# A change to a kernel

A Trainium2 kernel in raw Bass. Each change is traced through the code before it is run; then its result is given, and at the end why.

## The inputs

From the reference program:

~~~python
D_MODEL = 1024
BATCH = 1
SEQ = 1024
DEPTH = 1
N_META = 16
HEAD_DIM = 64
CONF_HEADS = 8
SC_HEADS = 8
CONF_W = CONF_HEADS * HEAD_DIM
SC_W = SC_HEADS * HEAD_DIM
MIX_W = CONF_W + SC_W
PROJ_W = 2 * CONF_W + 3 * SC_W
CONF_KERNEL = 31
SC_KERNEL = 3
N_GROUPS = 4
EXPERTS_PER_GROUP = 8
N_EXPERTS = N_GROUPS * EXPERTS_PER_GROUP
TOP_K_EXPERT = 2
D_EXPERT = 512
MOE_BLOCK = 256
EPS = 1e-6
kernel_name = "hymba_conformer_shortconv_hier_moe"
_drawn_inputs = setup_inputs
def setup_inputs(seed: int = 0) -> dict:
    key = jax.random.key(seed)
    ks = jax.random.split(key, 20)
    f32 = jnp.float32
    nrm = lambda k, shape, scale: jax.random.normal(k, shape, f32) * scale
    return {
        "x": nrm(ks[0], (BATCH, SEQ, D_MODEL), 1.0),
        "meta_tokens": nrm(ks[1], (N_META, D_MODEL), 1.0),
        "norm_mix_g": 1.0 + nrm(ks[2], (DEPTH, D_MODEL), 0.02),
        "w_in": nrm(ks[3], (DEPTH, D_MODEL, PROJ_W), D_MODEL ** -0.5),
        "conf_dw_w": nrm(ks[4], (DEPTH, CONF_KERNEL, CONF_W), CONF_KERNEL ** -0.5),
        "conf_dw_b": nrm(ks[5], (DEPTH, CONF_W), 0.02),
        "conf_ln_g": 1.0 + nrm(ks[6], (DEPTH, CONF_W), 0.02),
        "conf_ln_b": nrm(ks[7], (DEPTH, CONF_W), 0.02),
        "sc_conv_w": nrm(ks[8], (DEPTH, SC_KERNEL, SC_W), SC_KERNEL ** -0.5),
        "w_out": nrm(ks[9], (DEPTH, MIX_W, D_MODEL), MIX_W ** -0.5),
        "norm_ffn_g": 1.0 + nrm(ks[10], (DEPTH, D_MODEL), 0.02),
        "w_router_group": nrm(ks[11], (DEPTH, D_MODEL, N_GROUPS), D_MODEL ** -0.5),
        "b_router_group": nrm(ks[12], (DEPTH, N_GROUPS), 0.01),
        "w_router_expert": nrm(ks[13], (DEPTH, D_MODEL, N_EXPERTS), D_MODEL ** -0.5),
        "b_router_expert": nrm(ks[14], (DEPTH, N_EXPERTS), 0.01),
        "w_exp_gate": nrm(ks[15], (DEPTH, N_EXPERTS, D_MODEL, D_EXPERT), D_MODEL ** -0.5),
        "w_exp_up": nrm(ks[16], (DEPTH, N_EXPERTS, D_MODEL, D_EXPERT), D_MODEL ** -0.5),
        "w_exp_down": nrm(ks[17], (DEPTH, N_EXPERTS, D_EXPERT, D_MODEL), D_EXPERT ** -0.5),
        "final_norm_g": 1.0 + nrm(ks[18], (D_MODEL,), 0.02),
    }
def setup_inputs(seed=0):
    import zlib
    import numpy as np
    out = dict(_drawn_inputs(seed))
    spreads = {}
    factors = {'conf_ln_g': 3.148,
     'conf_ln_b': 3.46,
     'norm_ffn_g': 2.668,
     'b_router_group': 5.206,
     'b_router_expert': 5.513,
     'final_norm_g': 2.913}
    for name, (base, spread) in spreads.items():
        noise = np.random.default_rng([zlib.crc32(name.encode()), seed]).standard_normal(out[name].shape)
        drawn = base * np.exp(spread * noise) if base else spread * noise
        out[name] = __import__('jax').numpy.asarray(drawn.astype(out[name].dtype))
    for name, factor in factors.items():
        out[name] = (out[name] * factor).astype(out[name].dtype)
    return out
~~~

## The kernel

This version passes the check below. Parts that the changes do not touch are left out, as marked.

~~~python
import concourse.bass as bass
from concourse import mybir
from concourse.alu_op_type import AluOpType as ALU
ACT = mybir.ActivationFunctionType
AX = mybir.AxisListType
F32 = mybir.dt.float32
F32R = mybir.dt.float32r
I32 = mybir.dt.int32
U32 = mybir.dt.uint32
P = 128
D = 1024
KD = D // P
META = 16
SEQ = 1024
NT = SEQ // P
TG = META + SEQ
CW = 512
NJ = CW // P
TAPS, STAPS = 31, 3
# ... lines 20 to 23 left out
NCH = TAPS + 3 + STAPS
CB, LG, LB, SW = TAPS, TAPS + 1, TAPS + 2, TAPS + 3
NG, NEG = 4, 8
NE = NG * NEG
NL = NG + NE
F = 512
# ... lines 30 to 36 stand in the diff
    def __init__(self, eng, sem):
        self.eng, self.sem, self.n, self.term = eng, sem, 0, None
    def value(self):
        return self.n if self.term is None else self.term + self.n
    def step(self, ins):
        ins.then_inc(self.sem, 1)
        self.n += 1
        self.eng.wait_ge(self.sem, self.value())
# ... lines 45 to 47 left out
    def end(self, trips):
        assert self.n - self.saved == self.per, (self.n - self.saved, self.per)
        self.n = self.saved + self.per * trips
        self.term = None
def trunk(nc, x, meta, w_in, chan, g_mix, w_out, g_ffn, w_rt, b_rt, w_gate, w_up, w_down, g_fin, out):
    hn_rows = nc.dram_tensor("hn_rows", (SEQ, D), F32).ap()
    y_rows = nc.dram_tensor("y_rows", (2 * SEQ, D), F32).ap()
    R1, R2, R3, R4, ST, SM = 0, 66560, 107520, 140288, 157056, 206208
    base0 = (nc.sbuf_base + 31) // 32 * 32
    def at(name, shape, dt, offset):
        return nc.alloc_sbuf_tensor_at(name, shape, dt, offset=base0 + offset)
# ... lines 59 to 73 left out
    mix = at("mix", [P, KD, SEQ], F32, R3)
    r = Bump(R3, R4)
    x_in = r("x_in", [P, 2, D])
    x_sc = r("x_sc", [P, 2, D])
    g_mix_b = r("g_mix_b", [P, D])
    r = Bump(R4, ST)
    a_buf = r("a_buf", [P, PAD + TG])
    cv = r("cv", [P, TG])
# ... lines 82 to 96 stand in the diff
    r = Bump(R4, ST)
    tri = r("tri", [P, P])
    ones = r("ones", [P, P])
# ... lines 100 to 105 left out
    asg_id = r("asg_id", [P, 2, NT])
    a1 = r("a1", [P, NT, NG, NEG])
    a2 = r("a2", [P, NT, NG, NEG])
    a12 = r("a12", [P, NT, NE])
    before = r("before", [P, NT + 1, NE])
    pos = r("pos", [P, NT, NE])
# ... lines 112 to 121 stand in the diff
    g_key = r("g_key", [P, NT, NG])
    sel = r("sel", [P, NT, NEG])
    sel2 = r("sel2", [P, NT, NEG])
    key = r("key", [P, NT, NEG])
    o1 = r("o1", [P, NT, NEG])
# ... lines 127 to 132 stand in the diff
    ro_i = r("ro_i", [P, 2, NT], I32)
    sl_f = r("sl_f", [P, 2, NT])
    ro_f = r("ro_f", [P, 2, NT])
    nblk = r("nblk", [P, NE])
# ... lines 137 to 144 left out
    gu_hi = at("gu_hi", [P, GUC, D], F32R, R1)
    gu_lo = at("gu_lo", [P, GUC, D], F32R, R1 + GUC * D * 4)
# ... lines 147 to 153 left out
    x_g = r("x_g", [P, D])
    y_sb = r("y_sb", [P, D])
    hid = r("hid", [P, F])
# ... lines 157 to 166 stand in the diff
    ones_cw = r("ones_cw", [P, P])
    chan_sb = r("chan_sb", [P, NJ * NCH])
    logit = r("logit", [P, NT, NL])
    w_rt_sb = r("w_rt_sb", [P, KD, NL])
    b_rt_b = r("b_rt_b", [P, NL])
    stat = r("stat", [P, 3, 32])
    eps = r("eps", [P, 1])
    gidx = r("gidx", [P, SLOTS], I32)
    sidx = r("sidx", [P, SLOTS], I32)
    wgt = r("wgt", [P, SLOTS])
    gidx_cur = r("gidx_cur", [P, 1], I32)
    sidx_cur = r("sidx_cur", [P, 1], I32)
    slot_tab = r("slot_tab", [1, 3 * SLOTS + 1], I32)
    ps = nc.alloc_psum_tensor("ps", [P, 8, 512], F32)
# ... lines 181 to 184 left out
    g3_in = sem("g3_in")
    x_full = [sem(f"x_full{i}") for i in range(2)]
    wi_full = [sem(f"wi_full{i}") for i in range(ROLES)]
    wo_full = [sem(f"wo_full{i}") for i in range(KD)]
    xr_full = [sem(f"xr_full{i}") for i in range(2)]
    hn_out = [sem(f"hn_out{i}") for i in range(2)]
    st_full = [sem(f"st_full{i}") for i in range(GUC + DNC)]
# ... lines 192 to 195 left out
    dve_own = sem("dve_own")
# ... lines 197 to 207 left out
    ev_dve = sem("ev_dve")
    conv_done = sem("conv_done")
    mean_done = sem("mean_done")
    cent_done = sem("cent_done")
    sq_done = sem("sq_done")
    var_done = sem("var_done")
    std_done = sem("std_done")
    nrm_done = sem("nrm_done")
    silu_done = sem("silu_done")
# ... lines 217 to 221 left out
    h_done = sem("h_done")
    hroot = sem("hroot")
    hn_done = sem("hn_done")
    hturned = sem("hturned")
    hnt_done = sem("hnt_done")
    rt_done = sem("rt_done")
    lg_done = sem("lg_done")
# ... lines 229 to 232 left out
    inv_in = sem("inv_in")
    inv_out = sem("inv_out")
# ... lines 235 to 237 left out
    gu_h = sem("gu_h")
    gu_l = sem("gu_l")
    dn_h = sem("dn_h")
    dn_l = sem("dn_l")
    gu_used = sem("gu_used")
    dn_used = sem("dn_used")
    idx_ok = sem("idx_ok")
# ... lines 245 to 248 left out
    xt_l = sem("xt_l")
# ... lines 250 to 253 left out
    ht_l = sem("ht_l")
    y_ev = sem("y_ev")
    y_out = sem("y_out")
    ys_full = [sem(f"ys_full{i}") for i in range(NT)]
    z_done = sem("z_done")
    froot = sem("froot")
    o_done = sem("o_done")
    o_out = [sem(f"o_out{i}") for i in range(2)]
    WO_SLOT = [5, 6, 7, 8, 9, 10, 11, 0]
# ... lines 263 to 268 stand in the diff
    block = block_cm.__enter__()
    @block.sync
    def _(sp):
# ... lines 272 to 274 left out
        sp.dma_start(g_mix_b[:], g_mix.partition_broadcast(P)).then_inc(param_in[0], 16)
        for q in (GL, UU):
            sp.dma_start(stage[:, q, :], w_in[q]).then_inc(wi_full[q], 16)
        sp.dma_start(chan_sb[:], chan).then_inc(param_in[1], 16)
        with sp.Fori(0, 3) as i:
            for half in range(2):
                sp.wait_ge(scaled, 2 * i + half + 1)
                sp.dma_start(x_in[:, half, :], x[bass.ds((2 * i + half + 1) * P, P), :]).then_inc(x_full[half], 16)
        sp.wait_ge(scaled, 7)
        sp.dma_start(x_in[:, 0, :], x[7 * P:8 * P, :]).then_inc(x_full[0], 16)
        for q in (CC, VV, BB):
            sp.dma_start(stage[:, q, :], w_in[q]).then_inc(wi_full[q], 16)
        for k in range(KD - 1):
            sp.dma_start(stage[:, WO_SLOT[k], :], w_out[k * P:(k + 1) * P, :]).then_inc(wo_full[k], 16)
        sp.dma_start(w_rt_sb[:], w_rt.rearrange("(k p) n -> p k n", p=P)).then_inc(param_in[2], 16)
        sp.dma_start(b_rt_b[:], b_rt.partition_broadcast(P)).then_inc(param_in[3], 16)
        with sp.Fori(0, NJ - 1) as j:
            for q in range(ROLES):
                sp.wait_ge(wi_l, ROLES * j + q + 1)
                sp.dma_start(stage[:, q, :], w_in[bass.ds(ROLES * j + ROLES + q, 1)].rearrange("a p n -> (a p) n")).then_inc(wi_full[q], 16)
        sp.wait_ge(wi_l, ROLES * NJ)
        sp.dma_start(stage[:, WO_SLOT[7], :], w_out[7 * P:8 * P, :]).then_inc(wo_full[7], 16)
        sp.wait_ge(proj, NJ * ROLES * 3)
        sp.dma_start(g_ffn_b[:], g_ffn.partition_broadcast(P)).then_inc(g2_in, 16)
        for t in range(2):
            sp.dma_start(x_res[:, t, :], x[t * P:(t + 1) * P, :]).then_inc(xr_full[t], 16)
        def load_expert(e, first, n, waits):
            for c in range(first, first + n):
                if waits is not None:
# ... lines 304 to 313 left out
                sp.dma_start(stage[:, c, :], ap).then_inc(st_full[c], 16)
        sp.wait_ge(wo_l, KD)
        load_expert(0, 0, GUC + DNC, None)
        with sp.Fori(0, 3) as i:
            for par in range(2):
                sp.wait_ge(hn_done, 2 * i + par + 1)
                sp.dma_start(hn_rows[bass.ds((2 * i + par) * P, P), :], hn[:, par, :]).then_inc(hn_out[par], 16)
                sp.dma_start(x_res[:, par, :], x[bass.ds((2 * i + par + 2) * P, P), :]).then_inc(xr_full[par], 16)
        for t in (6, 7):
            sp.wait_ge(hn_done, t + 1)
            sp.dma_start(hn_rows[t * P:(t + 1) * P, :], hn[:, t % 2, :]).then_inc(hn_out[t % 2], 16)
        load_expert(1, 0, GUC, (gu_l, 0))
        with sp.Fori(0, NE - 2) as e:
            load_expert(e + 2, 0, GUC, (gu_l, e * GUC + GUC))
# ... lines 328 to 343 stand in the diff
    def _(pool):
        own = Tally(pool, pool_own)
        nc.gpsimd.memset(x_in[:, 0, :], 0.0).then_inc(meta_zero, 1)
        own.step(nc.gpsimd.memset(ident[:], 0.0))
        nc.gpsimd.affine_select(out=ident[:], in_=ident[:], compare_op=ALU.not_equal, fill=1.0, base=0,
                                pattern=[[-1, P]], channel_multiplier=1).then_inc(consts, 1)
        nc.gpsimd.memset(ones_cw[:], 1.0 / CW).then_inc(consts, 1)
        for k in range(KD):
# ... lines 352 to 358 stand in the diff
                                pattern=[[1, P]], channel_multiplier=-1).then_inc(rconsts, 1)
        for ap, pattern, base, cm in (
                (iota_r[:], [[1, P]], 0, 0), (iota_s[:], [[1, SLOTS]], 0, 0), (part[:], [[0, 1]], 0, 1),
                (part1[:], [[0, 1]], 1, 1), (rev[:], [[-1, NEG]], NEG, 0), (thr[:], [[P, 7], [0, NE]], P, 0),
# ... lines 363 to 373 stand in the diff
        def gather(g, copies):
            if not isinstance(g, int) or g:
                pool.wait_ge(xt_done, g)
            nc.gpsimd.tensor_copy(gidx_cur[:], column(gidx, g)).then_inc(idx_ok, 1)
            pool.wait_ge(idx_ok, copies)
            nc.gpsimd.indirect_dma_start(out=x_g[:], out_offset=None, in_=hn_rows,
# ... lines 380 to 386 stand in the diff
            nc.gpsimd.indirect_dma_start(out=y_rows,
# ... lines 388 to 400 stand in the diff
        act.wait_ge(eps_ok, 1)
        def mean_root(src, junk_out, column, done):
            ssq = stat[:, 0, bass.ds(column, 1)] if not isinstance(column, int) else stat[:, 0, column:column + 1]
            rt = stat[:, 1, bass.ds(column, 1)] if not isinstance(column, int) else stat[:, 1, column:column + 1]
            own.step(nc.scalar.activation(junk_out, src, ACT.Square, accum_out=ssq))
            nc.scalar.activation(rt, ssq, ACT.Sqrt, bias=eps[:], scale=1.0 / D).then_inc(done, 1)
        def a0_root(n, half):
            if not isinstance(n, int) or n >= 2:
                act.wait_ge(turned, n - 1)
            act.wait_ge(x_full[half], 16 * ((n + (2 - half)) // 2) if isinstance(n, int) else n)
# ... lines 411 to 418 left out
        def wi_split(q, full):
            act.wait_ge(wi_full[q], full)
            nc.scalar.copy(wi_hi[:, q, :], stage[:, q, :]).then_inc(wi_h, 1)
# ... lines 422 to 442 left out
        def body_a(j, split_next):
            for b, (t0, n) in enumerate(BLK):
                act.wait_ge(proj, 15 * j + b + 1)
                nc.scalar.activation(sig[:, t0:t0 + n], ps[:, b, 0:n], ACT.Sigmoid).then_inc(ev_act, 1)
# ... lines 447 to 450 left out
            for b, (t0, n) in enumerate(BLK):
                act.wait_ge(proj, 15 * j + 6 + b + 1)
                nc.scalar.copy(c_sb[:, t0:t0 + n], ps[:, b, 0:n]).then_inc(ev_act, 1)
# ... lines 454 to 459 left out
        with act.Fori(0, NJ - 1) as j:
            body_a(j, True)
        body_a(NJ - 1, False)
        act.wait_ge(proj, NJ * 15)
# ... lines 464 to 529 stand in the diff
        act.wait_ge(exp_in, 2)
        nc.scalar.activation(vec[:, 5, :], vec[:, 4, :], ACT.Exp).then_inc(exp_out, 1)
        def gu_split(e1, c, used):
            if used is not None:
                act.wait_ge(gu_used, used + c + 1)
            act.wait_ge(st_full[c], e1 * 16 + 16)
            nc.scalar.copy(gu_hi[:, c, :], stage[:, c, :]).then_inc(gu_h, 1)
        def xt_copy(count):
            act.wait_ge(xt_done, count)
            for b in range(2):
                ins = nc.scalar.copy(xt_hi[:, 4 * b:4 * b + 4, :], ps[:, 4 + b, :].rearrange("p (k c) -> p k c", c=P))
# ... lines 541 to 551 stand in the diff
            ins.then_inc(y_ev, 1)
        act.wait_ge(op_done, NT)
# ... lines 554 to 560 stand in the diff
            beg = act.value_load(slot_tab[0:1, bass.ds(g + SLOTS, 1)], min_val=0, max_val=1) if not first_step else 1
            end = act.value_load(slot_tab[0:1, bass.ds(g + 2 * SLOTS, 1)] if not first_step else
                                 slot_tab[0:1, 2 * SLOTS:2 * SLOTS + 1], min_val=0, max_val=1)
            with act.If(end > 0):
# ... lines 565 to 568 left out
            with act.Else():
                if not first_step:
                    ht_copy(s)
                else:
                    act.wait_ge(gu_used, 1)
            act.wait_ge(gu_used, g * GUC + GUC)
            nc.scalar.activation(sil[:], ps[:, 0, :], ACT.Silu).then_inc(sil_done, 1)
            xt_copy(g + 2)
            def dn_split():
                for c in range(DNC):
                    if not first_step:
                        act.wait_ge(dn_used, s * DNC + c + 1)
                    act.wait_ge(st_full[GUC + c], e * 16 + 16)
                    nc.scalar.copy(dn_hi[:, c, :], stage[:, GUC + c, :]).then_inc(dn_h, 1)
            if first_step:
                dn_split()
# ... lines 585 to 601 stand in the diff
    def _(dve):
        own = Tally(dve, dve_own)
        v = nc.vector
        v.memset(eps[:], EPS).then_inc(eps_ok, 1)
        v.memset(a_buf[:, 0:PAD], 0.0).then_inc(ev_dve, 3)
        def a0_scale(n, half):
# ... lines 608 to 610 left out
            v.scalar_tensor_tensor(out=x_sc[:, half, :], in0=x_in[:, half, :], scalar=col(2), in1=g_mix_b[:],
                                   op0=ALU.mult, op1=ALU.mult).then_inc(scaled, 1)
# ... lines 613 to 622 left out
        def wi_low(q, count):
            dve.wait_ge(wi_h, count)
            v.tensor_tensor(wi_lo[:, q, :], stage[:, q, :], wi_hi[:, q, :].bitcast(F32), ALU.subtract).then_inc(wi_l, 1)
# ... lines 626 to 643 left out
        def body_a(j, split_next):
# ... lines 645 to 650 left out
            def taps(lo, hi):
                y = line(0)
                for k in range(lo, hi):
# ... lines 654 to 658 left out
                    if k == TAPS - 1:
                        ins.then_inc(conv_done, 1)
                        dve.wait_ge(conv_done, j + 1)
# ... lines 662 to 667 left out
            for b, (t0, n) in enumerate(BLK):
                dve.wait_ge(ev_act, 6 * j + b + 1)
                dve.wait_ge(proj, 15 * j + 3 + b + 1)
                v.tensor_tensor(a_buf[:, PAD + t0:PAD + t0 + n], ps[:, 3 + b, 0:n], sig[:, t0:t0 + n],
                                ALU.mult).then_inc(ev_dve, 1)
            low(UU)
            dve.wait_ge(ev_dve, 9 * j + 6)
# ... lines 675 to 677 left out
            for b, (t0, n) in enumerate(BLK):
                dve.wait_ge(ev_act, 6 * j + 3 + b + 1)
                dve.wait_ge(proj, 15 * j + 9 + b + 1)
                v.tensor_tensor(cv[:, t0:t0 + n], ps[:, 3 + b, 0:n], c_sb[:, t0:t0 + n], ALU.mult).then_inc(ev_dve, 1)
            low(VV)
            dve.wait_ge(ev_dve, 9 * j + 9)
# ... lines 684 to 691 left out
            for b, (t0, n) in enumerate(BLK):
# ... lines 693 to 699 left out
                v.tensor_tensor(seg, ps[:, b, skip:n], seg, ALU.mult).then_inc(ev_dve, 1)
            low(BB)
            taps(13, TAPS)
        with dve.Fori(0, NJ - 1) as j:
            own.loop(j, TAPS - 1 + STAPS)
# ... lines 705 to 725 stand in the diff
        def h_rows(t, par, full):
            dve.wait_ge(xr_full[par], full)
            dve.wait_ge(op_done, t + 1)
            hs = rows(t)
            for b in range(2):
# ... lines 731 to 764 stand in the diff
        lg_g = logit[:, :, 0:NG]
        lg_e = logit[:, :, NG:NL].rearrange("p t (g e) -> p t g e", g=NG)
        def spread(ap, n):
            return ap.unsqueeze(2).broadcast_to([P, ap.shape[1], n])
# ... lines 769 to 772 left out
        v.tensor_tensor(g_sh[:], lg_g, spread(m_g, NG), ALU.subtract).then_inc(exp_in, 1)
# ... lines 774 to 784 left out
        step(v.scalar_tensor_tensor(out=sel2[:], in0=o1[:], scalar=-3.0e38, in1=sel[:], op0=ALU.mult, op1=ALU.add))
        step(v.tensor_reduce(m_2, sel2[:], AX.X, ALU.max))
        v.tensor_tensor(diff, m_2, m_1, ALU.subtract).then_inc(exp_in, 1)
# ... lines 788 to 791 left out
        v.tensor_tensor(a12[:], flat1, flat2, ALU.add).then_inc(a_ready, 1)
        dve.wait_ge(exp_out, 2)
        step(v.tensor_reduce(g_sum, g_ex[:], AX.X, ALU.add))
        step(v.reciprocal(g_top, g_sum))
        step(v.tensor_scalar(den, q_e, 1.0, None, ALU.add))
# ... lines 797 to 802 stand in the diff
        for t in range(NT):
            step(v.tensor_tensor(before[:, t + 1, :], tot[:, t, :], before[:, t, :], ALU.add))
        step(v.tensor_tensor(pos[:], ps[:, 7, 0:256].rearrange("p (t e) -> p t e", e=NE), before[:, 0:NT, :], ALU.add))
# ... lines 806 to 814 left out
        v.tensor_scalar(slot_tab[0:1, 3 * SLOTS:3 * SLOTS + 1], s_end[0:1, NE - 1:NE], -1.0, None, ALU.add).then_inc(tab_in, 1)
        step(v.scalar_tensor_tensor(out=dest[:], in0=over_tiles(s_beg[:]), scalar=float(P), in1=pos[:],
                                    op0=ALU.mult, op1=ALU.add))
# ... lines 818 to 822 left out
        step(v.tensor_scalar(ro_i[:], dd_i[:], P - 1, None, ALU.bitwise_and))
        step(v.tensor_copy(sl_f[:], sl_i[:]))
# ... lines 825 to 836 stand in the diff
        step(v.tensor_copy(v_f[:], v_i[:]))
        step(v.tensor_tensor(gidx[:], v_f[:], inv[:], ALU.add))
        step(v.tensor_tensor(sidx[:], vm[:], inv[:], ALU.add))
        dve.wait_ge(tab_out, 1)
        v.tensor_copy(slot_tab[0:1, 0:3 * SLOTS].rearrange("p (k s) -> p k s", s=SLOTS),
                      ps[0:1, 5, 0:3 * P].rearrange("p (k s) -> p k s", s=P)[:, :, 0:SLOTS]).then_inc(tables, 1)
        def gu_low(e1, c):
            dve.wait_ge(gu_h, e1 * GUC + c + 1)
            v.tensor_tensor(gu_lo[:, c, :], stage[:, c, :], gu_hi[:, c, :].bitcast(F32), ALU.subtract).then_inc(gu_l, 1)
        def xt_low(count):
            dve.wait_ge(xt_h, count)
            for b in range(2):
                ins = v.tensor_tensor(xt_lo[:, 4 * b:4 * b + 4, :], split8(ps[:, 4 + b, :]),
                                      xt_hi[:, 4 * b:4 * b + 4, :].bitcast(F32), ALU.subtract)
            ins.then_inc(xt_l, 1)
# ... lines 852 to 861 stand in the diff
            beg = dve.value_load(slot_tab[0:1, bass.ds(g + SLOTS, 1)], min_val=0, max_val=1) if not first_step else 1
            end = dve.value_load(slot_tab[0:1, bass.ds(g + 2 * SLOTS, 1)] if not first_step else
                                 slot_tab[0:1, 2 * SLOTS:2 * SLOTS + 1], min_val=0, max_val=1)
            with dve.If(end > 0):
# ... lines 866 to 869 left out
            with dve.Else():
                if not first_step:
                    ht_low(s)
                else:
                    dve.wait_ge(gu_used, 1)
            dve.wait_ge(sil_done, g + 1)
            v.tensor_tensor(hid[:], ps[:, 1, :], sil[:], ALU.mult).then_inc(hid_done, 1)
            xt_low(g + 2)
            def dn_low():
                for c in range(DNC):
                    dve.wait_ge(dn_h, e * DNC + c + 1)
                    v.tensor_tensor(dn_lo[:, c, :], stage[:, GUC + c, :], dn_hi[:, c, :].bitcast(F32),
                                    ALU.subtract).then_inc(dn_l, 1)
            if first_step:
                dn_low()
            else:
                with dve.If(beg > 0):
                    dn_low()
# ... lines 888 to 914 stand in the diff
    def _(pe):
        mm = nc.tensor.matmul
        def three(o, s_hi, s_lo, m_hi_, m_lo_, start, stop):
            mm(o, s_hi, m_hi_, start=start, stop=False)
# ... lines 919 to 926 left out
        def a0_turn(n, half):
# ... lines 928 to 930 left out
            turn(x_sc[:, half, :], 2 * half, False).then_inc(turned, 1)
# ... lines 932 to 938 left out
        with pe.Fori(0, NJ) as j:
            for q in range(ROLES):
                pe.wait_ge(wi_l, ROLES * j + q + 1)
                for b, (t0, n) in enumerate(BLK):
                    if q == GL:
                        pe.wait_ge(ev_dve, 9 * j + b + 1)
                    elif q == CC:
                        pe.wait_ge(ev_act, 6 * j + b + 1)
                    elif q == VV:
                        pe.wait_ge(ev_dve, 9 * j + 3 + b + 1)
                    elif q == BB:
                        pe.wait_ge(ev_act, 6 * j + 3 + b + 1)
                    for k in range(KD):
# ... lines 952 to 967 stand in the diff
            if not isinstance(t, int) or t >= 2:
                pe.wait_ge(h_done, t - 1)
            for b in range(2):
                for k in range(KD):
                    ins = three(ps[:, 2 * par + b, :], m_hi[:, par, k, :], m_lo[:, par, k, :],
                                wo_hi[:, k, 512 * b:512 * b + 512], wo_lo[:, k, 512 * b:512 * b + 512], k == 0, k == KD - 1)
            ins.then_inc(op_done, 1)
        def turn_h(t, par):
            pe.wait_ge(hn_done, t + 1)
# ... lines 977 to 988 stand in the diff
        out_proj(0, 0)
        out_proj(1, 1)
        turn_h(0, 0)
# ... lines 992 to 1002 stand in the diff
        mm(ps[:, 7, 0:256], tri[:], a_all, start=True, stop=True)
        mm(ps[:, 7, 256:512], ones[:], a_all, start=True, stop=True).then_inc(ranks, 1)
        pe.wait_ge(tab_in, 1)
# ... lines 1006 to 1014 stand in the diff
            pe.wait_ge(gathered, count * 16)
# ... lines 1016 to 1022 stand in the diff
        def gate_up(g, e, middle):
            pe.wait_ge(xt_l, g + 1)
            if middle is not None:
                pe.wait_ge(hid_done, middle + 1)
            for c in range(GUC):
                pe.wait_ge(gu_l, e * GUC + c + 1)
                for kk in range(2):
                    k = 2 * (c // 2) + kk
                    cols = slice(512 * kk, 512 * kk + 512)
                    ins = three(ps[:, c % 2, :], xt_hi[:, k, :], xt_lo[:, k, :], gu_hi[:, c, cols], gu_lo[:, c, cols],
                                k == 0, k == KD - 1)
                ins.then_inc(gu_used, 1)
                if c == 3 and middle is not None:
# ... lines 1036 to 1042 stand in the diff
                    cols = slice(512 * n, 512 * n + 512)
                    ins = three(ps[:, 2 + n, :], ht_hi[:, c, :], ht_lo[:, c, :], dn_hi[:, c, cols], dn_lo[:, c, cols],
# ... lines 1045 to 1056 stand in the diff
                gate_up(s + 1, e, s)
                pe.wait_ge(xt_l, s + 2)
                turn_x(s + 3)
# ... lines 1060 to 1091 left out
~~~

## The check

Each version is built for the chip and then run in the instruction-level simulator with its race detector on. The run must end, and the outputs must be finite and agree with the reference within bounds. A version can fail by a data race, a semaphore race, a deadlock, NaN or inf, wrong values, a read of memory that it has not written, or a refusal by the build. The simulator fills memory that was never written with NaN and refuses most reads of bytes that still belong to an earlier tile.

## Change 1, to the kernel above

~~~diff
--- before.py
+++ after.py
@@ -30,7 +30,8 @@
 KF = F // P
 GUC, DNC = 8, 4
 MAXB = 2 * SEQ // P
-SLOTS = 48
+MAX_LAST = NE + MAXB - 2
+SLOTS = MAX_LAST + 4
 EPS = 1e-6
 OOB = 4096
 class Tally:
@@ -82,15 +83,15 @@
     sig = r("sig", [P, TG])
     c_sb = r("c_sb", [P, TG])
     r = Bump(R4, ST)
-    sq = r("sq", [P, NJ, 512])
-    std = r("std", [P, 512])
-    rstd = r("rstd", [P, 512])
+    sq = r("sq", [P, 2, NJ, 512])
     wo_hi = at("wo_hi", [P, KD, D], F32R, R1)
     wo_lo = at("wo_lo", [P, KD, D], F32R, R1 + KD * D * 4)
     r = Bump(R2, R3)
     m_hi = r("m_hi", [P, 2, KD, P], F32R)
     m_lo = r("m_lo", [P, 2, KD, P], F32R)
     x_res = r("x_res", [P, 2, D])
+    std = at("std", [P, 2, 512], F32, r.o)
+    rstd = at("rstd", [P, 2, 512], F32, r.o + 4096)
     hn = r("hn", [P, 2, D])
     hn_t = r("hn_t", [P, KD, P])
     g_ffn_b = r("g_ffn_b", [P, D])
@@ -112,10 +113,11 @@
     dest = r("dest", [P, NT, NE])
     prod = r("prod", [P, NT, NE])
     more = r("more", [P, 7, NE])
+    b_sq = r("b_sq", [P, D])
     r = Bump(R2, R3)
-    one_r = r("one_r", [P, 2 * NT, P])
+    one_r = r("one_r", [P, 2 * NT, P], F32R)
     one_s = r("one_s", [P, 2 * NT, SLOTS])
-    val_s = r("val_s", [P, 2 * NT, 2, SLOTS])
+    val_s = r("val_s", [P, 2 * NT, 3, SLOTS], F32R)
     g_sh = r("g_sh", [P, NT, NG])
     g_ex = r("g_ex", [P, NT, NG])
     g_one = r("g_one", [P, NT, NG])
@@ -127,6 +129,9 @@
     o2 = r("o2", [P, NT, NEG])
     vec = r("vec", [P, 12, NT])
     wk = r("wk", [P, 2, NT])
+    wk_hi = r("wk_hi", [P, 2, NT], F32R)
+    wk_lo = r("wk_lo", [P, 2, NT], F32R)
+    w_inv = r("w_inv", [P, SLOTS])
     dd = r("dd", [P, 2, NT])
     dd_i = r("dd_i", [P, 2, NT], I32)
     sl_i = r("sl_i", [P, 2, NT], I32)
@@ -157,10 +162,8 @@
     sil = r("sil", [P, F])
     r = Bump(R1, R3)
     ys = r("ys", [P, NT, 2, D])
-    g_fin_b = r("g_fin_b", [P, D])
-    z = r("z", [P, 2, D])
-    o_sb = r("o_sb", [P, 2, D])
     f_sq = r("f_sq", [P, D])
+    g_fin_b = at("g_fin_b", [P, D], F32, R2 + 2 * DNC * D * 4)
     stage = at("stage", [P, GUC + DNC, D], F32, ST)
     r = Bump(SM, SM + 6624)
     ident = r("ident", [P, P])
@@ -263,6 +266,8 @@
     A0C, BC, FC = 0, 9, 17
     def rows(t):
         return mix[:, :, bass.ds(t * P, P)] if not isinstance(t, int) else mix[:, :, t * P:(t + 1) * P]
+    def half(h):
+        return slice(512 * h, 512 * h + 512)
     def split8(ap):
         return ap.rearrange("p (k c) -> p k c", c=P)
     block_cm = nc.Block()
@@ -328,16 +333,17 @@
             load_expert(e + 1, GUC, DNC, (dn_l, e * DNC))
         load_expert(NE - 1, GUC, DNC, (dn_l, DNC * (NE - 2)))
         sp.wait_ge(tables, 1)
-        last = sp.value_load(slot_tab[0:1, 3 * SLOTS:3 * SLOTS + 1], min_val=NE - 1, max_val=SLOTS - 2)
+        last = sp.value_load(slot_tab[0:1, 3 * SLOTS:3 * SLOTS + 1], min_val=NE - 1, max_val=MAX_LAST)
+        sp.wait_ge(xt_l, last + 2)
+        sp.wait_ge(gu_used, last * GUC + GUC)
+        sp.dma_start(g_fin_b[:], g_fin.partition_broadcast(P)).then_inc(g3_in, 16)
         sp.wait_ge(y_out, last * 16 + 16)
         for t in range(NT):
             for k in range(2):
                 sp.dma_start(ys[:, t, k, :], y_rows[k * SEQ + t * P:k * SEQ + (t + 1) * P, :]).then_inc(ys_full[t], 16)
-            if t == 0:
-                sp.dma_start(g_fin_b[:], g_fin.partition_broadcast(P)).then_inc(g3_in, 16)
         for t in range(NT):
             sp.wait_ge(o_done, t + 1)
-            sp.dma_start(out[t * P:(t + 1) * P, :], o_sb[:, t % 2, :]).then_inc(o_out[t % 2], 16)
+            sp.dma_start(out[t * P:(t + 1) * P, :], ys[:, t, 1, :]).then_inc(o_out[t % 2], 16)
         for h in range(2):
             sp.wait_ge(o_out[h], 16 * NT // 2)
     @block.gpsimd
@@ -352,7 +358,7 @@
             pool.wait_ge(wo_h, k + 1)
             nc.gpsimd.tensor_tensor(wo_lo[:, k, :], stage[:, WO_SLOT[k], :], wo_hi[:, k, :].bitcast(F32),
                                     ALU.subtract).then_inc(wo_l, 1)
-        pool.wait_ge(silu_done, 2)
+        pool.wait_ge(var_done, 2)
         nc.gpsimd.memset(ones[:], 1.0).then_inc(rconsts, 1)
         own.step(nc.gpsimd.memset(tri[:], 1.0))
         nc.gpsimd.affine_select(out=tri[:], in_=tri[:], compare_op=ALU.is_gt, fill=0.0, base=0,
@@ -363,11 +369,14 @@
                 (asg_id[:], [[SEQ, 2], [P, NT]], 1, 1)):
             nc.gpsimd.iota(ap, pattern=pattern, base=base, channel_multiplier=cm,
                            allow_small_or_imprecise_dtypes=True).then_inc(rconsts, 1)
+        for c in range(GUC):
+            pool.wait_ge(gu_h, c + 1)
+            nc.gpsimd.tensor_tensor(gu_lo[:, c, :], stage[:, c, :], gu_hi[:, c, :].bitcast(F32), ALU.subtract).then_inc(gu_l, 1)
         pool.wait_ge(tables, 1)
         for h in range(2):
             pool.wait_ge(hn_out[h], 16 * NT // 2)
         nc.gpsimd.memset(x_g[:], 0.0).then_inc(xg_zero, 1)
-        last = pool.value_load(slot_tab[0:1, 3 * SLOTS:3 * SLOTS + 1], min_val=NE - 1, max_val=SLOTS - 2)
+        last = pool.value_load(slot_tab[0:1, 3 * SLOTS:3 * SLOTS + 1], min_val=NE - 1, max_val=MAX_LAST)
         pool.wait_ge(xg_zero, 1)
         def column(table, g):
             return table[:, g:g + 1] if isinstance(g, int) else table[:, bass.ds(g, 1)]
@@ -380,7 +389,8 @@
                                          in_offset=bass.IndirectOffsetOnAxis(ap=gidx_cur[:, 0:1].bitcast(U32), axis=0),
                                          bounds_check=g + SEQ - 1, oob_is_err=False).then_inc(gathered, 16)
         def scatter(g, copies):
-            pool.wait_ge(y_out, g * 16)
+            if not isinstance(g, int) or g:
+                pool.wait_ge(y_out, g * 16)
             nc.gpsimd.tensor_copy(sidx_cur[:], column(sidx, g)).then_inc(idx_ok, 1)
             pool.wait_ge(idx_ok, copies)
             pool.wait_ge(y_ev, g + 1)
@@ -388,13 +398,15 @@
                                          out_offset=bass.IndirectOffsetOnAxis(ap=sidx_cur[:, 0:1].bitcast(U32), axis=0),
                                          in_=y_sb[:], in_offset=None,
                                          bounds_check=g + 2 * SEQ - 1, oob_is_err=False).then_inc(y_out, 16)
-        gather(0, 1)
-        gather(1, 2)
-        with pool.Fori(0, SLOTS - 2) as i:
+        for g in range(3):
+            gather(g, g + 1)
+        gather(3, 4)
+        scatter(0, 5)
+        with pool.Fori(1, MAX_LAST) as i:
             with pool.If(i < last):
-                gather(i + 2, 2 * i + 3)
-                scatter(i, 2 * i + 4)
-        scatter(last, 2 * last + 3)
+                gather(i + 3, 2 * i + 4)
+                scatter(i, 2 * i + 5)
+        scatter(last, 2 * last + 4)
     @block.scalar
     def _(act):
         own = Tally(act, act_own)
@@ -464,66 +476,52 @@
         for k in range(KD):
             act.wait_ge(wo_full[k], 16)
             nc.scalar.copy(wo_hi[:, k, :], stage[:, WO_SLOT[k], :]).then_inc(wo_h, 1)
-        for h in range(2):
-            cols = slice(512 * h, 512 * h + 512)
-            act.wait_ge(cent_done, h + 1)
-            if h:
-                act.wait_ge(var_done, h)
-            for j in range(NJ):
-                ins = nc.scalar.activation(sq[:, j, :], mix[:, j, cols], ACT.Square)
-            ins.then_inc(sq_done, 1)
-            act.wait_ge(var_done, h + 1)
-            if h:
-                act.wait_ge(nrm_done, h)
-            nc.scalar.activation(std[:], ps[:, 2 + h, :], ACT.Sqrt, bias=eps[:]).then_inc(std_done, 1)
-        for h in range(2):
-            cols = slice(512 * h, 512 * h + 512)
-            act.wait_ge(nrm_done, h + 1)
-            for j in range(NJ):
-                c = j * NCH
-                ins = nc.scalar.activation(mix[:, j, cols], mix[:, j, cols], ACT.Silu, bias=chan_sb[:, c + LB:c + LB + 1],
-                                           scale=chan_sb[:, c + LG:c + LG + 1])
-            ins.then_inc(silu_done, 1)
         def m_split(t, par):
             if not isinstance(t, int) or t >= 2:
                 act.wait_ge(op_done, t - 1)
             nc.scalar.copy(m_hi[:, par], rows(t)).then_inc(mh_done, 1)
-        def b_root(t, par):
-            act.wait_ge(h_done, t + 1)
-            if isinstance(t, int):
-                if t >= 2:
-                    act.wait_ge(hn_out[par], 16 * (t // 2))
-            else:
-                act.wait_ge(hn_out[par], (t - par) * 8)
-            mean_root(rows(t), split8(hn[:, par, :]), t + BC, hroot)
-        def hnt_copy(t):
-            act.wait_ge(hturned, t + 1)
-            if not isinstance(t, int) or t >= 1:
-                act.wait_ge(rt_done, t)
-            for b in range(2):
-                ins = nc.scalar.copy(hn_t[:, 4 * b:4 * b + 4, :], ps[:, 4 + b, :].rearrange("p (k c) -> p k c", c=P))
-            ins.then_inc(hnt_done, 1)
-        act.wait_ge(silu_done, 2)
+        def squares(h):
+            act.wait_ge(cent_done, h + 1)
+            for j in range(NJ):
+                nc.scalar.activation(sq[:, h, j, :], mix[:, j, half(h)], ACT.Square).then_inc(sq_done, 1)
+        def deviation(h):
+            act.wait_ge(var_done, h + 1)
+            nc.scalar.activation(std[:, h, :], ps[:, 6 + h, :], ACT.Sqrt, bias=eps[:]).then_inc(std_done, 1)
+        def ln_silu(h):
+            act.wait_ge(nrm_done, h + 1)
+            for j in range(NJ):
+                c = j * NCH
+                ins = nc.scalar.activation(mix[:, j, half(h)], mix[:, j, half(h)], ACT.Silu,
+                                           bias=chan_sb[:, c + LB:c + LB + 1], scale=chan_sb[:, c + LG:c + LG + 1])
+            ins.then_inc(silu_done, 1)
+            act.wait_ge(silu_done, h + 1)
+        squares(0)
+        squares(1)
+        deviation(0)
+        deviation(1)
+        ln_silu(0)
         act.wait_ge(ev_dve, 3 + 9 * NJ)
         m_split(0, 0)
         m_split(1, 1)
-        b_root(0, 0)
+        ln_silu(1)
+        def b_root(t):
+            act.wait_ge(h_done, t + 1)
+            mean_root(rows(t), split8(b_sq[:]), t + BC, hroot)
+        def hnt_copy(t):
+            act.wait_ge(hturned, t + 1)
+            for b in range(2):
+                ins = nc.scalar.copy(hn_t[:, 4 * b:4 * b + 4, :], split8(ps[:, 4 + b, :]))
+            ins.then_inc(hnt_done, 1)
+        b_root(0)
         with act.Fori(0, 3) as i:
             own.loop(i, 2)
             for k in range(2):
                 m_split(2 * i + 2 + k, k)
-                act.wait_ge(hturned, 2 * i + k + 1)
-                act.wait_ge(rt_done, 2 * i + k)
-                for b in range(2):
-                    ins = nc.scalar.copy(hn_t[:, 4 * b:4 * b + 4, :], ps[:, 4 + b, :].rearrange("p (k c) -> p k c", c=P))
-                ins.then_inc(hnt_done, 1)
-                par = 1 - k
-                act.wait_ge(h_done, 2 * i + k + 2)
-                act.wait_ge(hn_out[par], 16 * i + 16 * k)
-                mean_root(rows(2 * i + 1 + k), split8(hn[:, par, :]), 2 * i + 1 + k + BC, hroot)
+                hnt_copy(2 * i + k)
+                b_root(2 * i + 1 + k)
             own.end(3)
         hnt_copy(6)
-        b_root(7, 1)
+        b_root(7)
         hnt_copy(7)
         act.wait_ge(exp_in, 1)
         nc.scalar.activation(g_ex[:], g_sh[:], ACT.Exp).then_inc(exp_out, 1)
@@ -541,11 +539,10 @@
             ins.then_inc(xt_h, 1)
         def ht_copy(s):
             act.wait_ge(ht_done, s + 1)
-            act.wait_ge(dn_used, s * DNC)
             nc.scalar.copy(ht_hi[:], ps[:, 6, :].rearrange("p (k c) -> p k c", c=P)).then_inc(ht_h, 1)
-        def y_copy(s):
+        def y_copy(s, copies):
             act.wait_ge(dn_used, s * DNC + DNC)
-            act.wait_ge(y_out, s * 16)
+            act.wait_ge(idx_ok, copies)
             for n in range(2):
                 ins = nc.scalar.activation(y_sb[:, 512 * n:512 * n + 512], ps[:, 2 + n, :], ACT.Copy,
                                            scale=wgt[:, bass.ds(s, 1)])
@@ -554,7 +551,7 @@
         for c in range(GUC):
             gu_split(0, c, None)
         act.wait_ge(tables, 1)
-        last = act.value_load(slot_tab[0:1, 3 * SLOTS:3 * SLOTS + 1], min_val=NE - 1, max_val=SLOTS - 2)
+        last = act.value_load(slot_tab[0:1, 3 * SLOTS:3 * SLOTS + 1], min_val=NE - 1, max_val=MAX_LAST)
         def body_c(s, first_step):
             g = 0 if first_step else s + 1
             e = act.value_load(slot_tab[0:1, bass.ds(g, 1)], min_val=0, max_val=NE - 1) if not first_step else 0
@@ -585,17 +582,17 @@
             else:
                 with act.If(beg > 0):
                     dn_split()
-                y_copy(s)
+                y_copy(s, 2 * s + 5)
         xt_copy(1)
         body_c(None, True)
-        with act.Fori(0, SLOTS - 2) as s:
+        with act.Fori(0, MAX_LAST) as s:
             with act.If(s < last):
                 body_c(s, False)
         ht_copy(last)
-        y_copy(last)
+        y_copy(last, 2 * last + 4)
         for t in range(NT):
             act.wait_ge(z_done, t + 1)
-            own.step(nc.scalar.activation(f_sq[:], z[:, t % 2, :], ACT.Square, accum_out=stat[:, 0, FC + t:FC + t + 1]))
+            own.step(nc.scalar.activation(f_sq[:], ys[:, t, 0, :], ACT.Square, accum_out=stat[:, 0, FC + t:FC + t + 1]))
             nc.scalar.activation(stat[:, 1, FC + t:FC + t + 1], stat[:, 0, FC + t:FC + t + 1], ACT.Sqrt, bias=eps[:],
                                  scale=1.0 / D).then_inc(froot, 1)
     @block.vector
@@ -705,21 +702,23 @@
             body_a(j, True)
             own.end(NJ - 1)
         body_a(NJ - 1, False)
-        for h in range(2):
-            cols = slice(512 * h, 512 * h + 512)
+        def center(h):
             dve.wait_ge(mean_done, h + 1)
             for j in range(NJ):
-                ins = v.tensor_tensor(mix[:, j, cols], mix[:, j, cols], ps[:, h, :], ALU.subtract)
+                ins = v.tensor_tensor(mix[:, j, half(h)], mix[:, j, half(h)], ps[:, 4 + h, :], ALU.subtract)
             ins.then_inc(cent_done, 1)
-        for h in range(2):
-            cols = slice(512 * h, 512 * h + 512)
+        def normalise(h):
             dve.wait_ge(std_done, h + 1)
-            own.step(v.reciprocal(rstd[:], std[:]))
-            dve.wait_ge(sq_done, h + 1)
+            own.step(v.reciprocal(rstd[:, h, :], std[:, h, :]))
+            dve.wait_ge(sq_done, NJ * (h + 1))
             for j in range(NJ):
-                ins = v.tensor_tensor(mix[:, j, cols], mix[:, j, cols], rstd[:], ALU.mult)
+                ins = v.tensor_tensor(mix[:, j, half(h)], mix[:, j, half(h)], rstd[:, h, :], ALU.mult)
             ins.then_inc(nrm_done, 1)
             dve.wait_ge(nrm_done, h + 1)
+        center(0)
+        center(1)
+        normalise(0)
+        normalise(1)
         def m_low(t, par):
             dve.wait_ge(mh_done, t + 1)
             v.tensor_tensor(m_lo[:, par], rows(t), m_hi[:, par].bitcast(F32), ALU.subtract).then_inc(ml_done, 1)
@@ -731,34 +730,44 @@
                 ins = v.tensor_tensor(hs[:, 4 * b:4 * b + 4, :], split8(ps[:, 2 * par + b, :]),
                                       split8(x_res[:, par, 512 * b:512 * b + 512]), ALU.add)
             ins.then_inc(h_done, 1)
-        def hn_rows_of(t, par):
+        def hn_rows_of(t, par, stored):
             col = (lambda k: stat[:, k, bass.ds(t + BC, 1)]) if not isinstance(t, int) else (lambda k: stat[:, k, BC + t:BC + t + 1])
             dve.wait_ge(hroot, t + 1)
+            if stored is not None:
+                dve.wait_ge(hn_out[par], stored)
             own.step(v.reciprocal(col(2), col(1)))
             v.scalar_tensor_tensor(out=hn[:, par, :], in0=rows(t), scalar=col(2), in1=g_ffn_b[:],
                                    op0=ALU.mult, op1=ALU.mult).then_inc(hn_done, 1)
-        def logits(t):
+        def logits(t, par):
             dve.wait_ge(rt_done, t + 1)
             o = logit[:, bass.ds(t, 1), :].rearrange("p a n -> p (a n)") if not isinstance(t, int) else logit[:, t, :]
-            v.tensor_tensor(o, ps[:, 6, 0:NL], b_rt_b[:], ALU.add).then_inc(lg_done, 1)
+            v.tensor_tensor(o, ps[:, 6 + par, 0:NL], b_rt_b[:], ALU.add).then_inc(lg_done, 1)
         dve.wait_ge(g2_in, 16)
         dve.wait_ge(param_in[3], 16)
         m_low(0, 0)
         m_low(1, 1)
         h_rows(0, 0, 16)
-        hn_rows_of(0, 0)
-        with dve.Fori(0, 3) as i:
+        hn_rows_of(0, 0, None)
+        m_low(2, 0)
+        h_rows(1, 1, 16)
+        hn_rows_of(1, 1, None)
+        m_low(3, 1)
+        logits(0, 0)
+        h_rows(2, 0, 32)
+        hn_rows_of(2, 0, 16)
+        with dve.Fori(0, 2) as i:
             own.loop(i, 2)
             for k in range(2):
-                m_low(2 * i + 2 + k, k)
-                h_rows(2 * i + 1 + k, 1 - k, 16 * i + 16 + 16 * k)
-                hn_rows_of(2 * i + 1 + k, 1 - k)
-                logits(2 * i + k)
-            own.end(3)
+                m_low(2 * i + 4 + k, k)
+                logits(2 * i + 1 + k, 1 - k)
+                h_rows(2 * i + 3 + k, 1 - k, 16 * i + 32 + 16 * k)
+                hn_rows_of(2 * i + 3 + k, 1 - k, 16 * i + 16 + 16 * k)
+            own.end(2)
+        logits(5, 1)
         h_rows(7, 1, 64)
-        hn_rows_of(7, 1)
-        logits(6)
-        logits(7)
+        hn_rows_of(7, 1, 48)
+        logits(6, 0)
+        logits(7, 1)
         dve.wait_ge(lg_done, NT)
         dve.wait_ge(rconsts, 9)
         step = own.step
@@ -797,6 +806,8 @@
         step(v.reciprocal(r_den, den))
         step(v.tensor_tensor(wk[:, 0, :], g_top, r_den, ALU.mult))
         step(v.tensor_tensor(wk[:, 1, :], wk[:, 0, :], q_e, ALU.mult))
+        step(v.tensor_copy(wk_hi[:], wk[:]))
+        step(v.tensor_tensor(wk_lo[:], wk[:], wk_hi[:].bitcast(F32), ALU.subtract))
         step(v.memset(before[:, 0, :], 0.0))
         dve.wait_ge(ranks, 1)
         tot = ps[:, 7, 256:512].rearrange("p (t e) -> p t e", e=NE)
@@ -825,12 +836,16 @@
         step(v.tensor_copy(ro_f[:], ro_i[:]))
         v.tensor_tensor(one_r[:], over_tiles(iota_r[:], 2 * NT), spread(ro_f[:].rearrange("p k t -> p (k t)"), P), ALU.is_equal).then_inc(inv_in, 1)
         step(v.tensor_tensor(one_s[:], over_tiles(iota_s[:], 2 * NT), spread(sl_f[:].rearrange("p k t -> p (k t)"), SLOTS), ALU.is_equal))
-        for k, a in enumerate((asg_id, wk)):
-            v.tensor_tensor(val_s[:, :, k, :], one_s[:], spread(a[:].rearrange("p k t -> p (k t)"), SLOTS), ALU.mult).then_inc(inv_in, 1)
+        for k, a in enumerate((asg_id, wk_hi, wk_lo)):
+            v.tensor_tensor(val_s[:, :, k, :], one_s[:], spread(a[:].bitcast(F32).rearrange("p k t -> p (k t)"), SLOTS),
+                            ALU.mult).then_inc(inv_in, 1)
+        for h in range(2):
+            dve.wait_ge(hn_out[h], 16 * NT // 2)
         dve.wait_ge(inv_out, 1)
         step(v.tensor_scalar(vm[:], ps[:, 6, 0:SLOTS], -1.0, None, ALU.add))
         step(v.tensor_scalar(inv[:], ps[:, 6, 0:SLOTS], 0.0, float(OOB), ALU.is_equal, ALU.mult))
-        step(v.tensor_copy(wgt[:], ps[:, 6, SLOTS:2 * SLOTS]))
+        step(v.tensor_copy(w_inv[:], ps[:, 6, SLOTS:2 * SLOTS]))
+        step(v.tensor_tensor(wgt[:], ps[:, 6, 2 * SLOTS:3 * SLOTS], w_inv[:], ALU.add))
         step(v.tensor_scalar(v_f[:], vm[:], 0.0, None, ALU.max))
         step(v.tensor_copy(v_i[:], v_f[:]))
         step(v.tensor_scalar(v_i[:], v_i[:], SEQ - 1, None, ALU.bitwise_and))
@@ -852,10 +867,9 @@
         def ht_low(s):
             dve.wait_ge(ht_h, s + 1)
             v.tensor_tensor(ht_lo[:], split8(ps[:, 6, :]), ht_hi[:].bitcast(F32), ALU.subtract).then_inc(ht_l, 1)
-        for c in range(GUC):
-            gu_low(0, c)
+        dve.wait_ge(gu_l, GUC)
         dve.wait_ge(tables, 1)
-        last = dve.value_load(slot_tab[0:1, 3 * SLOTS:3 * SLOTS + 1], min_val=NE - 1, max_val=SLOTS - 2)
+        last = dve.value_load(slot_tab[0:1, 3 * SLOTS:3 * SLOTS + 1], min_val=NE - 1, max_val=MAX_LAST)
         def body_c(s, first_step):
             g = 0 if first_step else s + 1
             e = dve.value_load(slot_tab[0:1, bass.ds(g, 1)], min_val=0, max_val=NE - 1) if not first_step else 0
@@ -888,27 +902,22 @@
                 dve.nop()
         xt_low(1)
         body_c(None, True)
-        with dve.Fori(0, SLOTS - 2) as s:
+        with dve.Fori(0, MAX_LAST) as s:
             with dve.If(s < last):
                 body_c(s, False)
         ht_low(last)
         def f_out(t):
-            par = t % 2
             dve.wait_ge(froot, t + 1)
             step(v.reciprocal(stat[:, 2, FC + t:FC + t + 1], stat[:, 1, FC + t:FC + t + 1]))
-            if t >= 2:
-                dve.wait_ge(o_out[par], 16 * (t // 2))
-            v.scalar_tensor_tensor(out=o_sb[:, par, :], in0=z[:, par, :], scalar=stat[:, 2, FC + t:FC + t + 1],
+            v.scalar_tensor_tensor(out=ys[:, t, 1, :], in0=ys[:, t, 0, :], scalar=stat[:, 2, FC + t:FC + t + 1],
                                    in1=g_fin_b[:], op0=ALU.mult, op1=ALU.mult).then_inc(o_done, 1)
         dve.wait_ge(g3_in, 16)
         for t in range(NT):
-            par = t % 2
             dve.wait_ge(ys_full[t], 32)
-            if t >= 2:
-                dve.wait_ge(o_done, t - 1)
-            step(v.tensor_tensor(split8(z[:, par, :]), rows(t), split8(ys[:, t, 0, :]), ALU.add))
-            v.tensor_tensor(z[:, par, :], z[:, par, :], ys[:, t, 1, :], ALU.add).then_inc(z_done, 1)
+            step(v.tensor_tensor(split8(ys[:, t, 0, :]), rows(t), split8(ys[:, t, 0, :]), ALU.add))
+            v.tensor_tensor(ys[:, t, 0, :], ys[:, t, 0, :], ys[:, t, 1, :], ALU.add).then_inc(z_done, 1)
             if t >= 1:
+                dve.wait_ge(z_done, t + 1)
                 f_out(t - 1)
         f_out(NT - 1)
     @block.tensor
@@ -952,16 +961,17 @@
                         ins = three(ps[:, 3 * (q % 2) + b, 0:n], wi_hi[:, q, k * P:(k + 1) * P], wi_lo[:, q, k * P:(k + 1) * P],
                                     xn_hi[:, k, t0:t0 + n], xn_lo[:, k, t0:t0 + n], k == 0, k == KD - 1)
                     ins.then_inc(proj, 1)
-        pe.wait_ge(conv_done, NJ)
-        pe.wait_ge(ev_dve, 3 + 9 * NJ)
+        pe.wait_ge(ev_dve, 3 + 9 * (NJ - 1) + 6)
+        for j in range(NJ):
+            pe.wait_ge(conv_done, j + 1)
+            for h in range(2):
+                ins = mm(ps[:, 4 + h, :], ones_cw[:], mix[:, j, half(h)], start=j == 0, stop=j == NJ - 1)
+                if j == NJ - 1:
+                    ins.then_inc(mean_done, 1)
         for h in range(2):
             for j in range(NJ):
-                ins = mm(ps[:, h, :], ones_cw[:], mix[:, j, 512 * h:512 * h + 512], start=j == 0, stop=j == NJ - 1)
-            ins.then_inc(mean_done, 1)
-        for h in range(2):
-            pe.wait_ge(sq_done, h + 1)
-            for j in range(NJ):
-                ins = mm(ps[:, 2 + h, :], ones_cw[:], sq[:, j, :], start=j == 0, stop=j == NJ - 1)
+                pe.wait_ge(sq_done, h * NJ + j + 1)
+                ins = mm(ps[:, 6 + h, :], ones_cw[:], sq[:, h, j, :], start=j == 0, stop=j == NJ - 1)
             ins.then_inc(var_done, 1)
         def out_proj(t, par):
             pe.wait_ge(ml_done, t + 1)
@@ -977,12 +987,10 @@
             if not isinstance(t, int) or t >= 1:
                 pe.wait_ge(hnt_done, t)
             turn(hn[:, par, :], 4, False).then_inc(hturned, 1)
-        def router(t):
+        def router(t, par):
             pe.wait_ge(hnt_done, t + 1)
-            if not isinstance(t, int) or t >= 1:
-                pe.wait_ge(lg_done, t)
             for k in range(KD):
-                ins = mm(ps[:, 6, 0:NL], hn_t[:, k, :], w_rt_sb[:, k, :], start=k == 0, stop=k == KD - 1)
+                ins = mm(ps[:, 6 + par, 0:NL], hn_t[:, k, :], w_rt_sb[:, k, :], start=k == 0, stop=k == KD - 1)
             ins.then_inc(rt_done, 1)
         pe.wait_ge(wo_l, KD)
         pe.wait_ge(param_in[2], 16)
@@ -992,11 +1000,11 @@
         with pe.Fori(0, 3) as i:
             for k in range(2):
                 out_proj(2 * i + 2 + k, k)
-                router(2 * i + k)
+                router(2 * i + k, k)
                 turn_h(2 * i + 1 + k, 1 - k)
-        router(6)
+        router(6, 0)
         turn_h(7, 1)
-        router(7)
+        router(7, 1)
         pe.wait_ge(rconsts, 9)
         pe.wait_ge(a_ready, 1)
         a_all = a12[:].rearrange("p t e -> p (t e)")
@@ -1006,9 +1014,9 @@
         for k in range(3):
             ins = mm(ps[0:1, 5, k * P:(k + 1) * P], tab[:, k:k + 1], ident[:], start=True, stop=True)
         ins.then_inc(tab_out, 1)
-        pe.wait_ge(inv_in, 3)
+        pe.wait_ge(inv_in, 4)
         for a in range(2 * NT):
-            ins = mm(ps[:, 6, 0:2 * SLOTS], one_r[:, a, :], val_s[:, a].rearrange("p k s -> p (k s)"),
+            ins = mm(ps[:, 6, 0:3 * SLOTS], one_r[:, a, :], val_s[:, a].rearrange("p k s -> p (k s)"),
                      start=a == 0, stop=a == 2 * NT - 1)
         ins.then_inc(inv_out, 1)
         def turn_x(count):
@@ -1016,7 +1024,6 @@
             turn(x_g[:], 4, True).then_inc(xt_done, 1)
         def turn_hid(s):
             pe.wait_ge(hid_done, s + 1)
-            pe.wait_ge(ht_l, s)
             for k in range(KF):
                 ins = nc.tensor.transpose(ps[:, 6, k * P:(k + 1) * P], hid[:, k:F:KF], ident[:])
             ins.then_inc(ht_done, 1)
@@ -1036,7 +1043,6 @@
                     turn_hid(middle)
         def down(s, e):
             pe.wait_ge(ht_l, s + 1)
-            pe.wait_ge(y_ev, s)
             for c in range(DNC):
                 pe.wait_ge(dn_l, e * DNC + c + 1)
                 for n in range(2):
@@ -1045,12 +1051,12 @@
                                 c == 0, c == DNC - 1)
                 ins.then_inc(dn_used, 1)
         pe.wait_ge(tables, 1)
-        last = pe.value_load(slot_tab[0:1, 3 * SLOTS:3 * SLOTS + 1], min_val=NE - 1, max_val=SLOTS - 2)
+        last = pe.value_load(slot_tab[0:1, 3 * SLOTS:3 * SLOTS + 1], min_val=NE - 1, max_val=MAX_LAST)
         turn_x(1)
         gate_up(0, 0, None)
         pe.wait_ge(xt_l, 1)
         turn_x(2)
-        with pe.Fori(0, SLOTS - 2) as s:
+        with pe.Fori(0, MAX_LAST) as s:
             with pe.If(s < last):
                 e = pe.value_load(slot_tab[0:1, bass.ds(s + 1, 1)], min_val=0, max_val=NE - 1)
                 e_before = pe.value_load(slot_tab[0:1, bass.ds(s, 1)], min_val=0, max_val=NE - 1)
~~~

### Trace

1. Hunks, in order.
- MAX_LAST = 32+16-2 = 46 and SLOTS = 50.
- `sq` takes two halves; `std`/`rstd` move onto the bytes of `hn`; `half(h)` is added.
- `b_sq` joins R4; `one_r`/`val_s` become F32R with three value planes; `wk_hi`, `wk_lo`, `w_inv` are new.
- `z`, `o_sb` are dropped, `f_sq` and `g_fin_b` move.
- SP: g_fin loads earlier, out is stored from `ys[:, t, 1, :]`.
- Pool: waits `var_done`, makes expert 0's `gu_lo`, gathers one block further ahead.
- ACT: layer norm reordered, squares go to `b_sq`, waits removed from `hnt_copy`, `ht_copy`; `y_copy` waits `idx_ok`.
- DVE: center/normalise split, logits by parity, routing loop shifted, tail in place.
- PE: mean in banks 4,5, variance in 6,7, router in 6+par; three waits removed.

2. Space. `sq` is 2*4*512*4 = 16384 and R4..ST is 16768. R4 routing: tri, ones and iota_r 1536, iota_s 200, small tables about 1000, asg/a1/a2/a12/before/pos/dest/prod/more about 8200, b_sq 4096: about 15 KB by the visible shapes; lines 100 to 105 are left out, but the names in the iota list supply them. m_hi+m_lo+x_res+hn+hn_t+g_ffn_b = 40960 = R3-R2, unchanged. std+rstd = 8192, exactly `hn`. SM sums to about 5.7 KB of 6624.

3. Do the new PSUM banks collide? Phase A uses `3 * (q % 2) + b`: VV is the last user of 3 to 5, BB uses 0 to 2. `pe.wait_ge(ev_dve, 3 + 9 * (NJ - 1) + 6)` is 36. The count starts at 3 and each j adds 3 for UU, 3 for VV, 3 for BB, so 36 means the last VV read is over. Means may enter banks 4,5 while BB is read from 0 to 2. Two groups interleave, but in separate banks, so neither `start` clears the other's bits (the Trainium skill, PSUM: the zero region is one bank). Each j waits `conv_done, j + 1` before reading mix j.

4. Layer norm. center(h) waits mean_done h+1; with h inner, half 0's last matmul increments first. squares write `sq` after cent_done, which follows all DVE reads of a_buf, cv, sig, c_sb in DVE order. Variance waits h*4+j+1: 1..4, then 5..8, matching eight increments. std is written after var_done, hence after PE finished wi_lo beneath it. normalise waits sq_done 4 or 8 before overwriting mix. `act.wait_ge(silu_done, h + 1)` precedes m_split(0) and (1), which read columns 0 to 255, all in half 0, and ev_dve 39 covers the other rows. Tiles 4 to 7 are split after ln_silu(1). rstd's last reads precede `hn`'s first write on DVE, with nrm_done waited.

5. Pool's earlier start: tri and ones overlay `sq`.

6. Can the shifted routing loop deadlock? DVE: m_low 0,1, h0, hn0, m_low2, h1, hn1, m_low3, logits0, h2, hn2. hn1 needs hroot 2, from b_root(1) after hnt_copy(0), after turn_h(0), which needs hn_done 1: available. logits0 needs router(0), after out_proj(2), which needs ml_done 3: available. Trip i=0,k=0: m_low(4), logits(1), where router(1) follows out_proj(3) with ml_done 4: available. Last trip i=1,k=1: m_low(7), logits(4), h6, hn6. Then logits(5): router(5) follows out_proj(7), needing ml_done 8 and h_done 6: both met. The waits close.

7. Counts: h_rows(3) waits xr_full[1] 32, h4 waits 48, h5 48, h6 64, h7 64; tile t is load t//2+1 on its parity, so these match. Stored: hn2 16, hn3 16, hn4 32, hn5 32, hn6 48, hn7 48, all earlier stores of that half. Two own steps per trip match `own.loop(i, 2)`.

8. Removed waits there. router(t) writes bank 6+par after hnt_done t+1, which rests on hn_done t+1; DVE issues logits(t-2) before hn(t) (logits0 before hn2, logits5 before hn7), and VectorE is strict FIFO. hnt_copy(t) without rt_done: hturned t+1 comes from turn_h(t), behind router(t-1), and the Trainium skill's TensorE page says matmuls complete in program order. b_root writes `b_sq`, so it needs no hn_out. Ranks in bank 7 follow a_ready, after lg_done 8.

9. Inversion. F32R operands pair on both sides; width 3*50 = 150 columns, one bank. asg ids reach 2048, powers and integers of at most 11 significant bits; weights go as hi plus lo and are summed, one PSUM input per VectorE instruction. inv_in now counts 1+3 = 4, as waited. The wider buffers push the R2 list: one_r 8192, one_s 3200, val_s 9600, later entries bring nblk's end to roughly 24.1 KB, while `hn` starts at 24576. The later tables may enter `hn`, still being stored. `dve.wait_ge(hn_out[h], 64)` guards what is written after inv_out. Whether s_end, s_beg, tab lie below 24576 depends on lines 137 to 144, left out; about 480 bytes are available and two NE tables plus a small tab need about 300. This stays a residual risk.

10. Expert 0's gu_lo on Pool waits gu_h c+1; the ACT copy follows op_done 8, so wo_lo beneath is dead. gu_l counts 1..8 come from Pool, and `dve.wait_ge(gu_l, GUC)` orders DVE's later increments behind them. ACT's splits need nothing that Pool does later.

11. Gather/scatter. Copies: gathers 1..4, scatter(0) 5, i=1: 6 and 7; scatter(i) = 2i+5; i=last-1 gives 2last+3, so final scatter 2last+4. y_copy(s, 2s+5) waits scatter(s)'s index copy, which Pool issues after `y_out` s*16: y_sb is free. Cycle? scatter(s) follows gather(s+3), needing xt_done s+3; PE's turn_x(s+3) precedes down(s), and ACT's xt_copy(s+3) precedes y_copy(s). No cycle. Gathers reach index last+2, at most 48 < 50, with OOB index in empty slots; that one extra gather is turned by nobody and touches only x_g. Its wait xt_done last+2 is met by the trip s=last-1.

12. Removed waits in the expert loop. down(s) into banks 2,3: ht_l s+1 rests on ht_copy(s), issued on ACT after y_copy(s-1). ht_copy(s) over ht_hi: y_copy(s-1) waited dn_used 4s. turn_hid(s) into bank 6: PE's down(s-1) waited ht_l s. All closed. Highest last: 32+floor(2016/128) = 47 blocks, last 46; loops reach 45.

13. Tail. g_fin_b at R2+32768 lies past dn_hi/dn_lo by its size; the waits xt_l last+2 and gu_used 8*last+8 match xt buffers there (lines 147 to 153 left out). f_sq overlaps dn_hi, dead by y_out. z in ys[t,0]: the first add is stepped, z_done t+1 is waited before f_out(t-1), and ys[t,1] is overwritten after its last read. For t=7, z_done 8 was waited.

14. Name check: `half` is an int loop variable in SP, where half() is not called. Whether an engine function using half() also has such a loop is in lines left out.

15. No printed line yields a fault. The riskiest new access is y_copy's write of y_sb without y_out, closed by `act.wait_ge(idx_ok, copies)` behind `pool.wait_ge(y_out, g * 16)`. The residual is the R2 tables near `hn`. The forecast is a pass.

Verdict before the run: it passes the check (chance of passing: 75 in 100).

### Result

The version passed the check.

## Why change 1 passed

A near version failed with a data race:

~~~text
RaceCondition: Single-core race (core 0)
WRITE(vm_118) without proper synchronization with prior op READ(hn_69) that updates hn_out0 to 64, but this WRITE only waited on hn_out0 >= 48. The prior op is SDMA packets on HWDGE queue of SP (qSPDynamicHW) engines 0,1,2,3,4,5,6,7,8,9,10,11,12,13,14,15 (#68 on engine 0).
Prior Instruction I-327 :  SP DMACopy wait:S[hn_done]>=7 out=[dt.float32@hn_rows_set+786432:[[1024, 128], [1, 1024]]] in=[dt.float32@hn_69_set:[[2048, 128], [1, 1024]]] queue=qSPDynamicHW mode=Copy oob_is_err=True cce_op=AluOpType.bypass single_packet=False ant_dge_precooked=True  update:S[hn_out0]+=16
[cut]
~~~

From that version to this one:

~~~diff
--- before.py
+++ after.py
@@ -840,4 +840,6 @@
             v.tensor_tensor(val_s[:, :, k, :], one_s[:], spread(a[:].bitcast(F32).rearrange("p k t -> p (k t)"), SLOTS),
                             ALU.mult).then_inc(inv_in, 1)
+        for h in range(2):
+            dve.wait_ge(hn_out[h], 16 * NT // 2)
         dve.wait_ge(inv_out, 1)
         step(v.tensor_scalar(vm[:], ps[:, 6, 0:SLOTS], -1.0, None, ALU.add))
~~~

The easiest place to break is the reuse of R2 by the routing tables. `SLOTS` 50, a third plane in `val_s`, and `wk_hi`, `wk_lo`, `w_inv` push later tables up. The printed shapes end with `nblk` near 24,096 bytes (assuming 32-byte padding), while `hn` starts at 24,576 and is still being stored by DMA.

The near version shows that `vm` does land on `hn`. DVE had waited only for `hn_out0 >= 48`, from `hn_rows_of` of tile 6. The store of tile 6 (`hn_done>=7`, offset 786432 = 6·128·1024) is the fourth on that half and raises it to 64. Nothing ordered the write of `vm` behind that read.

The rule, from the message: a write over bytes a DMA reads must be ordered behind that DMA, as a wait for its full count does. The DMA page agrees that only the full increment means completion.

Here `dve.wait_ge(hn_out[h], 16 * NT // 2)`, 64 for both halves, stands before the step that writes `vm`. In the earlier passing kernel the tables were about 3.9 KB smaller, so `vm` likely lay below `hn`; lines 137 to 144 are left out.

The waits removed from the expert loop rest on `ht_l`, `dn_used` and `idx_ok`. In the routing loop, `hnt_copy` without `rt_done` rests on matmul order, and `router` without `lg_done` rests on `hnt_done` and on DVE issuing `logits(t-2)` before the `hn` rows of tile t.

On a chip. No chip run of this version is shown, and a pass in the simulator leaves that open.

The trace in hindsight. Step 9 decided it: it computed the growth toward `hn` and named the `hn_out` wait as the guard for what follows `inv_out`. Step 9 also guessed that `s_end`, `s_beg` and `tab` need about 300 of 480 bytes; the race-free run shows no such early table collides there, though their addresses are not printed. Left-out lines also carry step 4 (`wi_lo` beneath `std`), step 13 (places of `dn_hi` and the xt buffers) and step 14. The pass settles those doubts in the simulator only.

To carry over. When tables packed over a buffer grow, add up their bytes to see which now reach it, and check that their first writer waits for the full count of every DMA still reading that buffer.
